# A change to a kernel

A Trainium2 kernel in raw Bass for eight cores. Each change is traced through the code before it is run; then its result is given, and at the end why.

## The inputs

From the reference program:

~~~python
D_MODEL = 1024
BATCH = 1
SEQ = 2048
DEPTH = 1
CHUNK = 64
HEAD_DIM = 64
RMS_EPS = 1e-6
NEG_INF = -1e30
A_HEADS = 8
A_WIDTH = A_HEADS * HEAD_DIM
A_LEFT_CHUNKS = 8
A_BAND = (A_LEFT_CHUNKS + 1) * CHUNK
REL_CLIP = 256
REL_TABLE = 2 * REL_CLIP + 1
B_Q_HEADS = 8
B_KV_HEADS = 2
B_GROUP = B_Q_HEADS // B_KV_HEADS
B_WIDTH = B_Q_HEADS * HEAD_DIM
B_KV_WIDTH = B_KV_HEADS * HEAD_DIM
B_WINDOW = 128
B_WINDOW_CHUNKS = B_WINDOW // CHUNK
B_BAND = B_WINDOW_CHUNKS * CHUNK
N_BRANCHES = 2
IN_WIDTHS = (A_WIDTH, A_WIDTH, A_WIDTH, A_WIDTH,
             B_WIDTH, B_KV_WIDTH, B_KV_WIDTH, B_WIDTH,
             N_BRANCHES * D_MODEL)
IN_COLS = int(sum(IN_WIDTHS))
IN_SPLITS = [int(v) for v in np.cumsum(IN_WIDTHS)[:-1]]
ATTN_SCALE = HEAD_DIM ** -0.5
kernel_name = "hybrid_chunked_relbias_swa_sink_gated"
_drawn_inputs = setup_inputs
def setup_inputs(seed: int = 0) -> dict:
    key = jax.random.key(seed)
    ks = jax.random.split(key, 10)
    f32 = jnp.float32
    x = jax.random.normal(ks[0], (BATCH, SEQ, D_MODEL), f32)
    g_pre = 1.0 + 0.05 * jax.random.normal(ks[1], (DEPTH, D_MODEL), f32)
    w_in = jax.random.normal(ks[2], (DEPTH, D_MODEL, IN_COLS), f32) * D_MODEL ** -0.5
    rel_bias = 0.1 * jax.random.normal(ks[3], (DEPTH, A_HEADS, REL_TABLE), f32)
    sinks = 0.5 * jax.random.normal(ks[4], (DEPTH, B_Q_HEADS), f32)
    w_branch_a = jax.random.normal(ks[5], (DEPTH, A_WIDTH, D_MODEL), f32) * A_WIDTH ** -0.5
    w_branch_b = jax.random.normal(ks[6], (DEPTH, B_WIDTH, D_MODEL), f32) * B_WIDTH ** -0.5
    w_out = jax.random.normal(ks[7], (DEPTH, D_MODEL, D_MODEL), f32) * D_MODEL ** -0.5
    g_post = 1.0 + 0.05 * jax.random.normal(ks[8], (DEPTH, D_MODEL), f32)
    return {"x": x, "g_pre": g_pre, "w_in": w_in, "rel_bias": rel_bias, "sinks": sinks,
            "w_branch_a": w_branch_a, "w_branch_b": w_branch_b, "w_out": w_out,
            "g_post": g_post}
def setup_inputs(seed=0):
    import zlib
    import numpy as np
    out = dict(_drawn_inputs(seed))
    spreads = {}
    factors = {'rel_bias': 2.778, 'sinks': 4.803}
    for name, (base, spread) in spreads.items():
        noise = np.random.default_rng([zlib.crc32(name.encode()), seed]).standard_normal(out[name].shape)
        drawn = base * np.exp(spread * noise) if base else spread * noise
        out[name] = __import__('jax').numpy.asarray(drawn.astype(out[name].dtype))
    for name, factor in factors.items():
        out[name] = (out[name] * factor).astype(out[name].dtype)
    return out
~~~

## The kernel

This version passes the check below. Parts that the changes do not touch are left out, as marked.

~~~python
from contextlib import ExitStack
import concourse.bass as bass
from concourse import mybir
F32 = mybir.dt.float32
F32R = mybir.dt.float32r
BF16 = mybir.dt.bfloat16
ALU = mybir.AluOpType
ACT = mybir.ActivationFunctionType
AX = mybir.AxisListType
NCORES = 8
P = 128
D = 1024
KT = D // P
HD = 64
CHUNK = 64
NH = 8
HP = NH // 2
SEQ = 2048
OWN = SEQ // NCORES
WARM, FILL = 10, 2
HALO = 512
SLAB = HALO + OWN
HALF_SLAB = SLAB // 2
TO, TH, TS = OWN // P, HALO // P, SLAB // P
A_TILES = 5
A_KEYS = A_TILES * P
B_KEYS = 3 * CHUNK
B_SLAB = CHUNK + OWN
REL = 513
REL_ROW = A_KEYS + P
REL_NEAR = REL_ROW - (A_KEYS - 1 - REL // 2)
EPS = 1e-6
STORES = (slice(0, 384), slice(384, 768), slice(768, D))
MASKED = -1e30
FAR = 1e33
MOVED = (1, 3)
STEPS = TO * HP
HALF = D // 2
G_GROUPS = 4
UNIT = 1024
U_VA, U_KB, U_VB, U_KA, U_G, U_M, U_O, UNITS = 0, 4, 5, 6, 26, 42, 50, 58
U_Q = (10, 13, 16, 19)
U_Z = ((12, 15, 18, 21), (22, 23, 24, 25))
SLOTS, RAW_SLOTS = 3, 6
O_ORDER = [(0, 0), (0, 1), (1, 0), (1, 1), (0, 2), (0, 3), (1, 2), (1, 3)]
BANK_COLS = 6
BANK_KB, BANK_VB = 6, 7
BANK_KA = (0, 2, 4, 6)
BANK_Q = (0, 1, 2, 3)
BANK_Z = (6, 4)
BANK_WARM = 7
BANK_G = 6
BANK_PT = (4, 5)
Y0 = 2 * P
def build_program(nc):
    def dram(name, shape, kind="ExternalInput"):
        return nc.dram_tensor(name, shape, F32, kind=kind).ap()
# ... lines 58 to 66 left out
    with ExitStack() as ctx:
        def sb(name, shape, dt=F32):
            at = -(-nc.sbuf_base // 32) * 32
            return ctx.enter_context(nc.sbuf_tensor(name, shape, dt)), at
        def over(name, shape, at, dt=F32):
            return nc.alloc_sbuf_tensor_at(name, shape, dt, offset=at)
        def sem(name):
            return ctx.enter_context(nc.semaphore(name))
        act_hi, _ = sb("act_hi", [P, KT, SLAB], F32R)
        act_lo, _ = sb("act_lo", [P, KT, SLAB], F32R)
        q_hi, q_lo = [a[:, :, 0:HALO].rearrange("p (i j) (b n) -> p i j b n", j=2, b=2) for a in (act_hi, act_lo)]
        mT_hi, mT_lo = act_hi[:, :, 0:OWN], act_lo[:, :, 0:OWN]
        xt, xt_at = sb("xt_raw", [P, KT, SLAB])
        gates = over("gates", [P, TO, G_GROUPS, HALF], xt_at)
        z = over("z", [P, TO, 2, HALF], xt_at + TO * G_GROUPS * HALF * 4)
        k_a, k_a_at = sb("k_a", [P, NH, SLAB], F32R)
        x_sq = over("x_sq", [P, TS, D], k_a_at)
        k_b, _ = sb("k_b", [P, 2, B_SLAB], F32R)
        v_a, v_a_at = sb("v_a", [P, TS, NH * HD])
        m = over("m", [P, TO, D], v_a_at)
        v_b, _ = sb("v_b", [P, TO, 2 * HD])
        v_bh, _ = sb("v_bh", [P, TO, 2 * HD])
        bias, bias_at = sb("bias", [P, NH, A_KEYS])
        kept, _ = sb("kept", [P, NH, len(MOVED), P])
# ... lines 91 to 93 left out
        dist, _ = sb("dist", [P, TO, B_KEYS], BF16)
        pa, pa_at = sb("pa", [P, 2, 2, A_KEYS])
# ... lines 96 to 98 left out
        rstd_cols = over("rstd_cols", [P, SLAB], pb_at)
        side = over("side", [P, TO, HALF], pa_at)
        squares_o = over("squares_o", [P, HALF], pa_at + TO * HALF * 4)
        y, _ = sb("y", [P, 2, P])
        yT_hi, yT_at = sb("yT_hi", [P, KT, OWN], F32R)
        yT_lo, _ = sb("yT_lo", [P, KT, OWN], F32R)
        rel_raw = over("rel_raw", [NH, REL], yT_at)
        rel_row = over("rel_row", [NH, REL_ROW], yT_at + 4 * 520)
        w_raw, _ = sb("w_raw", [P, RAW_SLOTS, UNIT])
        w_hi, _ = sb("w_hi", [P, SLOTS, UNIT], F32R)
        w_lo, _ = sb("w_lo", [P, SLOTS, UNIT], F32R)
        ident, _ = sb("ident", [P, P])
        ones, _ = sb("ones", [P, P])
        small, _ = sb("small_sb", [P, KT + NH + TH + 1])
# ... lines 113 to 116 left out
        nsink, _ = sb("nsink", [P, 2, HP])
        rmax, _ = sb("rmax", [P, 6])
        nmax, _ = sb("nmax", [P, 4])
        rsum, _ = sb("rsum", [P, 2, 4])
        rinv, _ = sb("rinv", [P, 4])
        esink, _ = sb("esink", [P, 2])
        mhalf, _ = sb("mhalf", [P, TS])
        ssx, _ = sb("ssx", [P, TS])
        var, _ = sb("var", [P, TS])
        r0, _ = sb("r0", [P, TS])
        r1, _ = sb("r1", [P, TS])
        rstd, _ = sb("rstd", [P, TS])
        hrstd, _ = sb("hrstd", [P, TO])
        ssq, _ = sb("ssq", [P, 2, TO])
        rstd_o, _ = sb("rstd_o", [P, TO])
        ps = ctx.enter_context(nc.psum_tensor("ps", [P, 8, 512], F32))
        scores = [ps[:, 2 * j:2 * j + 2, :].rearrange("p b n -> p (b n)") for j in range(2)]
        SC_A, SC_B = P, P + A_KEYS
        def as_f32(ap):
            return ap.bitcast(F32)
        def b_thirds(par):
            return pb[:, par, :, :].rearrange("p j n -> p (j n)").rearrange("p (a n) -> p a n", n=P)
        def bank_cols(bank, n):
            return ps[:, bank:bank + 2, :].rearrange("p b n -> p (b n)")[:, 0:n]
        raw_full = [sem(f"raw_full{i}") for i in range(RAW_SLOTS)]
        first_full, first_hi, first_lo = sem("first_full"), sem("first_hi"), sem("first_lo")
        hi_ready, lo_ready, unit_done = sem("hi_ready"), sem("lo_ready"), sem("unit_done")
# ... lines 144 to 156 left out
            sem("va_act"), sem("va_dve"), sem("vb_staged"), sem("vb_turned"), sem("vb_read")
        k_scaled, k_hi, k_done = sem("k_scaled"), sem("k_hi"), sem("k_done")
        q_scaled, q_split, q_done = sem("q_scaled"), sem("q_split"), sem("q_done")
        z_tanh, z_done, gate_read = sem("z_tanh"), sem("z_done"), sem("gate_read")
        qk_done, biased_b, scores_read = sem("qk_done"), sem("biased_b"), sem("scores_read")
        part_max, joint_max = sem("part_max"), sem("joint_max")
        nmax_a, max_b, nmax_b, sink_arg = sem("nmax_a"), sem("max_b"), sem("nmax_b"), sem("sink_arg")
        exp_a, exp_b, exp_sink = sem("exp_a"), sem("exp_b"), sem("exp_sink")
        sum_b, inv_raw, inv_ready = sem("sum_b"), sem("inv_raw"), sem("inv_ready")
        turn = [sem(f"turn{i}") for i in range(4)]
        pt_ready = [sem(f"pt_ready{i}") for i in range(4)]
        pv_done, y_ready, yt_done, yt_hi, yt_read = \
            sem("pv_done"), sem("y_ready"), sem("yt_done"), sem("yt_hi"), sem("yt_read")
        merge_a, merge_b, m_ready, mt_done, mt_hi, mt_lo = \
            [sem(n) for n in ("merge_a", "merge_b", "m_ready", "mt_done", "mt_hi", "mt_lo")]
        row_done, out_sq, weighed, sq_sum, var_o, pow_o, newton_o, added = \
            [sem(n) for n in ("row_done", "out_sq", "weighed", "sq_sum", "var_o", "pow_o", "newton_o", "added")]
        tail_full, stored = sem("tail_full"), sem("stored")
        BIAS_OPS = len(MOVED) + TH + 2
# ... lines 176 to 178 left out
            def load_w(u):
                if u >= RAW_SLOTS:
                    sp.wait_ge(lo_ready, u - RAW_SLOTS + 1)
                sp.dma_start(w_raw[:, u % RAW_SLOTS, :], w_in[u]).then_inc(raw_full[u % RAW_SLOTS], 16)
            def load_x(k):
                sp.dma_start(xt[:, k, :], xt_in[k]).then_inc(x_full[k], 16)
            def halves(region):
                flat = region.rearrange("p n -> (p n)").rearrange("(i p n) -> i p n", i=2, p=P)
                return flat[0], flat[1]
# ... lines 188 to 256 left out
        def _(act):
            def split_hi(u):
                act.wait_ge(raw_full[u % RAW_SLOTS], 16 * (u // RAW_SLOTS + 1))
                if u >= SLOTS:
                    act.wait_ge(unit_done, u - SLOTS + 1)
                act.activation(w_hi[:, u % SLOTS, :], w_raw[:, u % RAW_SLOTS, :], ACT.Copy).then_inc(hi_ready, 1)
            def x_high(k, cols=slice(0, SLAB)):
                act.activation(act_hi[:, k, cols], xt[:, k, cols], ACT.Copy, scale=gpre[:, k:k + 1]).then_inc(x_hi, 1)
            def x_square(tile):
                act.wait_ge(rows_full[tile], 16)
                act.activation(x_sq[:, tile, :], x_sq[:, tile, :], ACT.Square,
                               accum_out=ssx[:, tile:tile + 1]).then_inc(x_squared, 1)
            def k_high(n, dst, src):
                act.wait_ge(k_scaled, n + 1)
                for j in range(2):
                    act.activation(dst(j)[0:HD], src[HD * j:HD * j + HD], ACT.Copy).then_inc(k_hi, 1)
            def v_b_rows():
                act.wait_ge(vb_turned, 1)
                act.wait_ge(consts, 3)
                turned = ps[:, BANK_VB, 0:3 * P].rearrange("p (a n) -> p a n", n=P)
                act.activation(v_b[:, :, :], turned[:, 1:3, :], ACT.Copy).then_inc(vb_read, 1)
                for t in range(TO):
                    for j in range(2):
                        act.activation(v_bh[HD * j:HD * j + HD, t, HD * j:HD * j + HD],
                                       turned[HD * t:HD * t + HD, t, HD * j:HD * j + HD], ACT.Copy).then_inc(vb_read, 1)
            def q_high(hp):
                act.wait_ge(q_scaled, hp + 1)
                src = ps[:, BANK_Q[hp], :].rearrange("p (b n) -> p b n", b=2)
                for j in range(2):
                    for half in range(2):
                        act.activation(q_hi[HD * half:HD * half + HD, hp, j, :, :], src[HD * j:HD * j + HD],
                                       ACT.Copy).then_inc(q_split, 1)
            def z_half(br):
                act.wait_ge(unit_done, U_Z[br][-1] + 1)
                for t in range(TO):
                    act.activation(z[:, t, br, :], ps[:, BANK_Z[br] + t, :], ACT.Tanh, scale=hrstd[:, t:t + 1]).then_inc(z_tanh, 1)
            def gate_half(g):
                act.wait_ge(unit_done, U_G + 4 * g + 4)
                for t in range(TO):
                    act.activation(gates[:, t, g, :], ps[:, BANK_G + t, :], ACT.Tanh, scale=hrstd[:, t:t + 1]).then_inc(gate_read, 1)
            def exps(s):
                par = s % 2
                act.wait_ge(nmax_a, s + 1)
                for j in range(2):
                    act.activation(pa[:, par, j, :], pa[:, par, j, :], ACT.Exp, bias=nmax[:, j:j + 1],
                                   accum_out=rsum[:, par, j:j + 1]).then_inc(exp_a, 1)
                act.wait_ge(nmax_b, s + 1)
                for j in range(2):
                    act.activation(pb[:, par, j, :], pb[:, par, j, :], ACT.Exp, bias=nmax[:, 2 + j:3 + j],
                                   accum_out=rsum[:, par, 2 + j:3 + j]).then_inc(exp_b, 1)
                act.wait_ge(sink_arg, s + 1)
                act.activation(esink[:, :], esink[:, :], ACT.Exp).then_inc(exp_sink, 1)
            def p_turned(s):
                for j in range(2):
                    act.wait_ge(turn[j], s + 1)
                    act.activation(pa[:, s % 2, j, 0:4 * P], ps[:, BANK_PT[j], :], ACT.Copy).then_inc(pt_ready[j], 1)
            def y_high(s):
                hp, t = divmod(s, TO)
                act.wait_ge(yt_done, s + 1)
                act.activation(yT_hi[:, hp::HP, t * P:t * P + P],
                               ps[:, BANK_PT[0], 0:Y0].rearrange("p (b n) -> p b n", b=2), ACT.Copy).then_inc(yt_hi, 1)
            def m_high(c):
                for i in range(2):
                    act.wait_ge(mt_done, 2 * c + i + 1)
                    act.activation(mT_hi[:, 4 * c + 2 * i:4 * c + 2 * i + 2, :],
                                   ps[:, 4 * c + i, :].rearrange("p (k n) -> p k n", k=2), ACT.Copy).then_inc(mt_hi, 1)
            def square(n):
                t, h = divmod(n, 2)
                act.wait_ge(row_done, n + 1)
                if n:
                    act.wait_ge(out_sq, n)
                else:
                    act.wait_ge(m_ready, 2 * TO)
                act.activation(squares_o[:, :], ps[:, 2 * h + t, :], ACT.Square,
                               accum_out=ssq[:, h, t:t + 1]).then_inc(out_sq, 1)
# ... lines 332 to 374 left out
            for u in range(U_Q[0], U_G - 1):
                split_hi(u + 3)
                for hp in range(HP):
                    if u == U_Q[hp] + 1:
                        q_high(hp)
                if u == U_Z[0][-1]:
                    z_half(0)
            exps(0)
            z_half(1)
            for i in range(STEPS):
                if i < STEPS - 1:
                    split_hi(U_G + 2 * i + 2)
# ... lines 387 to 410 left out
        def _(dve):
            def split_lo(u):
                dve.wait_ge(hi_ready, u)
                dve.tensor_tensor(w_lo[:, u % SLOTS, :], w_raw[:, u % RAW_SLOTS, :], as_f32(w_hi[:, u % SLOTS, :]),
                                  ALU.subtract).then_inc(lo_ready, 1)
# ... lines 416 to 425 left out
            def x_low(k):
                dve.wait_ge(x_hi, k + 2)
                dve.scalar_tensor_tensor(out=act_lo[:, k, :], in0=xt[:, k, :], scalar=gpre[:, k:k + 1],
                                         in1=as_f32(act_hi[:, k, :]), op0=ALU.mult, op1=ALU.subtract).then_inc(x_lo, 1)
            def refine(done, n, guess, v, dst):
                t = r1[:, 0:guess.shape[1]]
                dve.scalar_tensor_tensor(out=t, in0=guess, scalar=-0.5, in1=guess, op0=ALU.mult, op1=ALU.mult).then_inc(done, 1)
                dve.wait_ge(done, n + 1)
                dve.tensor_tensor(t, t, v, ALU.mult).then_inc(done, 1)
                dve.wait_ge(done, n + 2)
                dve.scalar_tensor_tensor(out=dst, in0=t, scalar=1.5, in1=guess, op0=ALU.add, op1=ALU.mult).then_inc(done, 1)
                dve.wait_ge(done, n + 3)
            def k_scale(n, cols, c0):
                dve.tensor_tensor(cols, cols, rstd_cols[:, c0:SLAB], ALU.mult).then_inc(k_scaled, 1)
            def k_low(n, dst, src):
                dve.wait_ge(k_hi, 2 * n + 2)
                for j in range(2):
                    o = dve.tensor_tensor(dst(j)[HD:P], src[HD * j:HD * j + HD], as_f32(dst(j)[0:HD]), ALU.subtract)
                o.then_inc(k_done, 1)
            def q_scale(hp):
                cols = ps[:, BANK_Q[hp], :].rearrange("p (b n) -> p b n", b=2)
                dve.wait_ge(unit_done, U_Q[hp] + 2)
                dve.scalar_tensor_tensor(out=cols, in0=cols, scalar=HD ** -0.5,
                                         in1=rstd_cols[:, HALO:SLAB].unsqueeze(1).broadcast_to([P, 2, OWN]),
                                         op0=ALU.mult, op1=ALU.mult).then_inc(q_scaled, 1)
            def q_low(hp):
                src = ps[:, BANK_Q[hp], :].rearrange("p (b n) -> p b n", b=2)
                dve.wait_ge(q_split, 4 * hp + 4)
                for j in range(2):
                    for half in range(2):
                        at = slice(HD * half, HD * half + HD)
                        o = dve.tensor_tensor(q_lo[at, hp, j, :, :], src[HD * j:HD * j + HD],
                                              as_f32(q_hi[at, hp, j, :, :]), ALU.subtract)
                o.then_inc(q_done, 1)
            def z_gate(br):
                for t in range(TO):
                    dve.wait_ge(z_tanh, 2 * br + t + 1)
                    dve.scalar_tensor_tensor(out=z[:, t, br, :], in0=z[:, t, br, :], scalar=1.0,
                                             in1=ps[:, BANK_Z[br] + t, :], op0=ALU.add, op1=ALU.mult).then_inc(z_done, 1)
            def a_tiles(cols):
                return cols.rearrange("p (a n) -> p a n", n=P)
            def softmax_args(s):
                hp, t = divmod(s, TO)
                par = s % 2
                dve.wait_ge(qk_done, s + 1)
                for j in range(2):
                    slope = 2.0 ** (-8.0 / NH * (hp + HP * j + 1))
                    for at, lo, hi in ([(0, 0, B_KEYS)] if j else [(0, CHUNK, B_KEYS), (P, 0, CHUNK)]):
                        o = dve.scalar_tensor_tensor(out=pb[:, par, j, at:at + hi - lo], in0=dist[:, t, lo:hi],
                                                     scalar=-slope, in1=scores[j][:, SC_B + lo:SC_B + hi],
                                                     op0=ALU.mult, op1=ALU.add)
                    o.then_inc(biased_b, 1)
                if t:
                    for j in range(2):
                        dve.tensor_tensor_reduce(a_tiles(pa[:, par, j, :])[:, 0::2, :], a_tiles(scores[j][:, SC_A:SC_A + A_KEYS])[:, 0::2, :],
                                                 a_tiles(bias[:, 2 * hp + j, :])[:, 0::2, :], 1.0, -3e38,
                                                 ALU.add, ALU.max, rmax[:, j:j + 1]).then_inc(part_max, 1)
                        dve.tensor_tensor_reduce(a_tiles(pa[:, par, j, :])[:, 1::2, :], a_tiles(scores[j][:, SC_A:SC_A + A_KEYS])[:, 1::2, :],
                                                 kept[:, 2 * hp + j, :, :], 1.0, -3e38,
                                                 ALU.add, ALU.max, rmax[:, 4 + j:5 + j]).then_inc(scores_read, 1)
                    dve.wait_ge(part_max, 2 * hp + 2)
                    dve.wait_ge(scores_read, 2 * s + 2)
                    dve.tensor_tensor(rmax[:, 0:2], rmax[:, 0:2], rmax[:, 4:6], ALU.max).then_inc(joint_max, 1)
                    dve.wait_ge(joint_max, hp + 1)
                else:
                    for j in range(2):
                        dve.tensor_tensor_reduce(pa[:, par, j, :], scores[j][:, SC_A:SC_A + A_KEYS],
                                                 bias[:, 2 * hp + j, :], 1.0, -3e38,
                                                 ALU.add, ALU.max, rmax[:, j:j + 1]).then_inc(scores_read, 1)
                    dve.wait_ge(scores_read, 2 * s + 2)
                dve.tensor_scalar(nmax[:, 0:2], rmax[:, 0:2], -1.0, None, ALU.mult).then_inc(nmax_a, 1)
                dve.wait_ge(biased_b, 2 * s + 2)
                dve.tensor_reduce(rmax[:, 2:4], pb[:, par, :, :], AX.X, ALU.max).then_inc(max_b, 1)
                dve.wait_ge(max_b, s + 1)
                dve.scalar_tensor_tensor(out=nmax[:, 2:4], in0=rmax[:, 2:4], scalar=-1.0, in1=nsink[:, :, hp],
                                         op0=ALU.mult, op1=ALU.min).then_inc(nmax_b, 1)
                dve.wait_ge(nmax_b, s + 1)
                dve.tensor_tensor(esink[:, :], sink[:, :, hp], nmax[:, 2:4], ALU.add).then_inc(sink_arg, 1)
            def inverse(s):
                t = par = s % TO
                dve.wait_ge(exp_sink, s + 1)
                dve.tensor_tensor(rsum[:, par, 2:4], rsum[:, par, 2:4], esink[:, :], ALU.add).then_inc(sum_b, 1)
                dve.wait_ge(sum_b, s + 1)
                dve.reciprocal(rinv[:, :], rsum[:, par, :]).then_inc(inv_raw, 1)
                dve.wait_ge(inv_raw, s + 1)
                dve.tensor_scalar(rinv[:, :], rinv[:, :], rstd[:, TH + t:TH + t + 1], None, ALU.mult).then_inc(inv_ready, 1)
            def p_turned(s):
                par = s % 2
                dve.wait_ge(turn[2], s + 1)
                dve.tensor_copy(pa[:, par, :, 4 * P:5 * P],
                                ps[:, BANK_PT[0], 0:2 * P].rearrange("p (j n) -> p j n", j=2)).then_inc(pt_ready[2], 1)
                dve.wait_ge(turn[3], s + 1)
                dve.tensor_copy(b_thirds(par), ps[:, BANK_PT[1], 0:3 * P].rearrange("p (a n) -> p a n", n=P))\
                   .then_inc(pt_ready[3], 1)
            def y_gated(s):
                hp, t = divmod(s, TO)
                dve.wait_ge(inv_ready, s + 1)
                dve.wait_ge(pv_done, s + 1)
                for br in range(2):
                    for j in range(2):
                        at = br * P + j * HD
                        o = dve.scalar_tensor_tensor(out=y[:, br, j * HD:j * HD + HD], in0=ps[:, BANK_PT[0], Y0 + at:Y0 + at + HD],
                                                     scalar=rinv[:, 2 * br + j:2 * br + j + 1],
                                                     in1=z[:, t, br, hp * P + j * HD:hp * P + j * HD + HD],
                                                     op0=ALU.mult, op1=ALU.mult)
                o.then_inc(y_ready, 1)
            def y_low(s):
                hp, t = divmod(s, TO)
                dve.wait_ge(yt_hi, s + 1)
                dve.tensor_tensor(yT_lo[:, hp::HP, t * P:t * P + P],
                                  ps[:, BANK_PT[0], 0:Y0].rearrange("p (b n) -> p b n", b=2),
                                  as_f32(yT_hi[:, hp::HP, t * P:t * P + P]), ALU.subtract).then_inc(yt_read, 1)
            def gate_a(c):
                dve.wait_ge(gate_read, 2 * G_GROUPS if c else 3 * TO)
                dve.wait_ge(unit_done, U_M + 4 * c + 3)
                for t in range(TO):
                    dve.scalar_tensor_tensor(out=m[:, t, c * HALF:c * HALF + HALF], in0=gates[:, t, 2 * c, :], scalar=1.0,
                                             in1=ps[:, 4 * c + t, :], op0=ALU.add, op1=ALU.mult).then_inc(merge_a, 1)
            def gate_b(c):
                dve.wait_ge(unit_done, U_M + 4 * c + 4)
                for t in range(TO):
                    dve.scalar_tensor_tensor(out=side[:, t, :], in0=gates[:, t, 2 * c + 1, :], scalar=1.0,
                                             in1=ps[:, 4 * c + 2 + t, :], op0=ALU.add, op1=ALU.mult).then_inc(merge_b, 1)
                for t in range(TO):
                    dve.wait_ge(merge_b, 2 * c + t + 1)
                    dve.tensor_tensor(m[:, t, c * HALF:c * HALF + HALF], m[:, t, c * HALF:c * HALF + HALF],
                                      side[:, t, :], ALU.add).then_inc(m_ready, 1)
            def m_low(c):
                for i in range(2):
                    dve.wait_ge(mt_hi, 2 * c + i + 1)
                    at = slice(4 * c + 2 * i, 4 * c + 2 * i + 2)
                    dve.tensor_tensor(mT_lo[:, at, :], ps[:, 4 * c + i, :].rearrange("p (k n) -> p k n", k=2),
                                      as_f32(mT_hi[:, at, :]), ALU.subtract).then_inc(mt_lo, 1)
            def weigh(h, t):
                dve.wait_ge(out_sq, 2 * t + h + 1)
                dve.scalar_tensor_tensor(out=out_rows[:, t, h * HALF:h * HALF + HALF], in0=ps[:, 2 * h + t, :], scalar=-0.5,
                                         in1=gpost[:, h * HALF:h * HALF + HALF], op0=ALU.mult, op1=ALU.mult).then_inc(weighed, 1)
# ... lines 563 to 609 left out
            for u in range(U_Q[0], U_G - 1):
# ... lines 611 to 614 left out
                for hp in range(HP):
                    if u == U_Q[hp] + 1:
                        q_low(hp)
                if u == U_Z[0][-1]:
                    z_gate(0)
                if u == U_Z[1][1]:
                    dve.wait_ge(bias_ready, BIAS_OPS)
                    dve.wait_ge(dist_ready, 2)
                    dve.wait_ge(nsink_ready, 1)
                    softmax_args(0)
            inverse(0)
            z_gate(1)
            softmax_args(1)
            p_turned(0)
            split_lo(U_G + 2)
# ... lines 630 to 684 left out
        def _(pe):
            def three(out_ap, lhs, rhs, start, stop):
                (lh, ll), (rh, rl) = lhs, rhs
                pe.matmul(out_ap, lh, rh, start=start, stop=False)
                pe.matmul(out_ap, lh, rl, start=False, stop=False)
                return pe.matmul(out_ap, ll, rh, start=False, stop=stop)
            def w_tile(u, k):
                return w_hi[:, u % SLOTS, k * P:k * P + P], w_lo[:, u % SLOTS, k * P:k * P + P]
            def w_row(u, i):
                return (w_hi[:, u % SLOTS, i * HALF:i * HALF + HALF], w_lo[:, u % SLOTS, i * HALF:i * HALF + HALF])
            def x_cols(k, c0, c1=SLAB):
                return act_hi[:, k, c0:c1], act_lo[:, k, c0:c1]
            def x_tile(k, tile):
                return x_cols(k, tile * P, tile * P + P)
            def yT_tile(k, t):
                return yT_hi[:, k, t * P:t * P + P], yT_lo[:, k, t * P:t * P + P]
            def mT_tile(k, t):
                return mT_hi[:, k, t * P:t * P + P], mT_lo[:, k, t * P:t * P + P]
            def row_part(u, quarter, bank, part):
                i, t = divmod(part, TO)
                k = 2 * quarter + i
                mm = three(ps[:, bank + t, :], x_tile(k, TH + t), w_row(u, i), k == 0, k == KT - 1)
                if part == 2 * TO - 1:
                    mm.then_inc(unit_done, 1)
            def gate_part(u, parts):
                g, first = (u - U_G) // 4, (u - U_G) % 4 == 0
                pe.wait_ge(lo_ready, u + 1)
                for part in parts:
                    if first and part < TO and g:
                        pe.wait_ge(gate_read, TO * (g - 1) + part + 1)
                    row_part(u, (u - U_G) % 4, BANK_G, part)
            def scores_of(s):
                hp, t = divmod(s, TO)
                if s:
                    pe.wait_ge(scores_read, 2 * s)
                for j in range(2):
                    for br, head, c0, m0, n in ((0, k_a[:, 2 * hp + j, :], t * P, SC_A, 3 * P),
                                                (0, k_a[:, 2 * hp + j, :], (t + 3) * P, SC_A + 3 * P, 2 * P),
                                                (1, k_b[:, j, :], t * P, SC_B, B_KEYS)):
                        cols = slice(t * P, t * P + P)
                        pe.matmul(scores[j][:, m0:m0 + n], q_hi[:, hp, j, br, cols], head[:, c0:c0 + n],
                                  start=True, stop=False)
                        mm = pe.matmul(scores[j][:, m0:m0 + n], q_lo[:, hp, j, br, cols], head[:, c0:c0 + n],
                                       start=False, stop=True)
                mm.then_inc(qk_done, 1)
            def turn_a(s):
                for j in range(2):
                    pe.wait_ge(exp_a, 2 * s + j + 1)
                    for x in range(4):
                        mm = pe.transpose(ps[:, BANK_PT[j], x * P:x * P + P], pa[:, s % 2, j, x * P:x * P + P], ident[:, :])
                    mm.then_inc(turn[j], 1)
            def turn_rest(s):
                pe.wait_ge(pt_ready[0], s + 1)
                for j in range(2):
                    mm = pe.transpose(ps[:, BANK_PT[0], j * P:j * P + P], pa[:, s % 2, j, 4 * P:5 * P], ident[:, :])
                mm.then_inc(turn[2], 1)
                pe.wait_ge(pt_ready[1], s + 1)
                pe.wait_ge(exp_b, 2 * s + 2)
                for x in range(3):
                    mm = pe.transpose(ps[:, BANK_PT[1], x * P:x * P + P], b_thirds(s % 2)[:, x, :], ident[:, :])
                mm.then_inc(turn[3], 1)
            def values_of(s):
                hp, t = divmod(s, TO)
                pe.wait_ge(pt_ready[2], s + 1)
                for j in range(2):
                    for x in range(A_TILES):
                        pe.matmul(ps[:, BANK_PT[0], Y0 + j * HD:Y0 + j * HD + HD], pa[:, s % 2, j, x * P:x * P + P],
                                  v_a[:, t + x, (2 * hp + j) * HD:(2 * hp + j + 1) * HD],
                                  start=(x == 0), stop=(x == A_TILES - 1))
                pe.wait_ge(pt_ready[3], s + 1)
                pt = b_thirds(s % 2)
                yb = Y0 + 2 * HD
                pe.matmul(ps[:, BANK_PT[0], yb:yb + 2 * HD], pt[:, 1, :], v_bh[:, t, :], start=True, stop=False)
                for j in range(2):
                    mm = pe.matmul(ps[:, BANK_PT[0], yb + j * HD:yb + j * HD + HD], pt[:, 2 * j, :],
                                   v_b[:, t, j * HD:j * HD + HD], start=False, stop=j == 1)
                mm.then_inc(pv_done, 1)
            def turn_y(s):
                pe.wait_ge(y_ready, s + 1)
                for br in range(2):
                    mm = pe.transpose(ps[:, BANK_PT[0], br * P:br * P + P], y[:, br, :], ident[:, :])
                mm.then_inc(yt_done, 1)
            def turn_m(c):
                pe.wait_ge(m_ready, 2 * c + 2)
                for kk in range(4):
                    for t in range(TO):
                        c0 = (kk % 2) * OWN + t * P
                        mm = pe.transpose(ps[:, 4 * c + kk // 2, c0:c0 + P],
                                          m[:, t, (4 * c + kk) * P:(4 * c + kk + 1) * P], ident[:, :])
                    if kk % 2:
                        mm.then_inc(mt_done, 1)
# ... lines 776 to 784 left out
            def out_part(u, t):
                h, pair = O_ORDER[u - U_O]
                for i in range(2):
                    k = 2 * pair + i
                    mm = three(ps[:, 2 * h + t, :], mT_tile(k, t), w_row(u, i), k == 0, k == KT - 1)
                return mm
            def keep_busy(n):
                for i in range(n):
                    pe.matmul(ps[:, BANK_WARM, 0:P], ones[:, :], ones[:, :], start=True, stop=True)
# ... lines 794 to 832 left out
            for n in range(HP):
# ... lines 834 to 845 left out
                if n == 0:
# ... lines 847 to 850 left out
                    mm.then_inc(vb_turned, 1)
            def q_unit(hp, br):
                u = U_Q[hp] + br
                pe.wait_ge(lo_ready, u + 1)
                for k in range(KT):
                    mm = three(ps[:, BANK_Q[hp], br * OWN:br * OWN + OWN], w_tile(u, k), x_cols(k, HALO), k == 0, k == KT - 1)
                mm.then_inc(unit_done, 1)
            def z_unit(br, quarter):
                u = U_Z[br][quarter]
                pe.wait_ge(lo_ready, u + 1)
                for part in range(2 * TO):
                    row_part(u, quarter, BANK_Z[br], part)
            pe.wait_ge(k_done, 2)
            q_unit(0, 0)
            q_unit(0, 1)
            pe.wait_ge(k_done, HP + 1)
            z_unit(0, 0)
            q_unit(1, 0)
            q_unit(1, 1)
            z_unit(0, 1)
            q_unit(2, 0)
            q_unit(2, 1)
            z_unit(0, 2)
            q_unit(3, 0)
            q_unit(3, 1)
            z_unit(0, 3)
            z_unit(1, 0)
            z_unit(1, 1)
            pe.wait_ge(q_done, HP)
            scores_of(0)
            z_unit(1, 2)
            z_unit(1, 3)
            pe.wait_ge(ident_ready, 1)
            pe.wait_ge(z_done, TO)
            for i in range(STEPS):
                ua, ub = U_G + 2 * i, U_G + 2 * i + 1
                last = i == STEPS - 1
                if not last:
                    scores_of(i + 1)
                if last:
                    gate_part(ua, range(2))
                if i:
                    turn_y(i - 1)
                gate_part(ua, range(2, 4) if last else range(4))
                if i:
                    pe.wait_ge(yt_read, i)
                else:
                    pe.wait_ge(z_done, 2 * TO)
                turn_a(i)
                gate_part(ub, range(2))
                turn_rest(i)
                gate_part(ub, range(2, 4))
                values_of(i)
            pe.wait_ge(scores_read, 2 * STEPS)
            for u in range(U_M, U_O):
                if u == U_M:
                    pe.wait_ge(yt_read, STEPS - 2)
                elif u == U_M + 1:
                    turn_y(STEPS - 1)
                elif u == U_M + 2:
                    pe.wait_ge(yt_read, STEPS)
                elif u == U_M + 6:
                    pe.wait_ge(gate_read, TO * G_GROUPS)
                elif u == U_M + 7:
                    turn_m(0)
# ... lines 916 to 932 left out
def lay_out(x, g_pre, w_in, rel_bias, sinks, w_branch_a, w_branch_b, w_out, g_post):
    import numpy as np
    w = w_in[0]
    c_qa, c_ka, c_va, c_za, c_qb, c_kb, c_vb, c_zb, c_g = 0, 512, 1024, 1536, 2048, 2560, 2688, 2816, 3328
    def columns(a):
        return a.reshape(KT, P, P).transpose(1, 0, 2).reshape(P, UNIT)
    def rows(a, pair):
        return a[2 * pair * P:2 * pair * P + 2 * P].reshape(2, P, HALF).transpose(1, 0, 2).reshape(P, UNIT)
    pairs = np.concatenate([np.arange(HD) + (HP * j + i) * HD for i in range(HP) for j in range(2)])
    zb, wb = w[:, c_zb:c_zb + NH * HD][:, pairs], w_branch_b[0][pairs]
    qb = w[:, c_qb:c_qb + NH * HD][:, pairs]
    def halves(block):
        return np.concatenate(np.split(block, 2, axis=1)).reshape(block.shape)
# ... lines 946 to 949 left out
    middle = {}
    for n in range(HP):
        middle[U_Q[n]] = columns(w[:, c_qa + n * P:c_qa + n * P + P])
        middle[U_Q[n] + 1] = columns(qb[:, n * P:n * P + P])
    for br, a in enumerate((w[:, c_za:c_za + HALF], zb)):
        middle.update({U_Z[br][i]: rows(a, i) for i in range(4)})
    units += [middle[u] for u in sorted(middle)]
    for c in (0, D, HALF, D + HALF):
        units += [rows(w[:, c_g + c:c_g + c + HALF], i) for i in range(4)]
# ... lines 959 to 977 left out
def kernel(**inputs):
    import numpy as np
    import concourse.bacc as bacc
    from concourse.bass_utils import run_bass_kernel_spmd
    maps = lay_out(**{name: np.asarray(a) for name, a in inputs.items()})
    nc = bacc.Bacc("TRN2", target_bir_lowering=False, num_devices=1, dynamic_dma_scratch_size=1024)
    build_program(nc)
    r = run_bass_kernel_spmd(nc, maps, core_ids=list(range(NCORES)))
    return np.concatenate([r.results[c]["out"].reshape(OWN, D) for c in range(NCORES)]).reshape(1, SEQ, D)
~~~

## The check

Each version is built for the chip and then run in the instruction-level simulator with its race detector on. The run must end, and the outputs must be finite and agree with the reference within bounds. A version can fail by a data race, a semaphore race, a deadlock, NaN or inf, wrong values, a read of memory that it has not written, or a refusal by the build. The simulator fills memory that was never written with NaN and refuses most reads of bytes that still belong to an earlier tile. The race detector takes semaphore waits and drains, with what follows from them, as order. Queue order serves between TensorE's matmuls and transposes, except in the row-tile case below; on another engine it does not order a compute instruction's write after an earlier compute instruction's read, whatever the distance. It also counts as data races, when nothing orders them, two engines on one PSUM bank and 32-partition quadrant, reads included; two matmuls from different row tiles of one tiling mode into one bank and quadrant; and two Pool instructions in which different Q7 cores both read or both write the same 16 partitions, the cores being counted from each operand's start partition. A wait on an engine's compute instruction covers its earlier compute instructions. Most reads of SBUF or PSUM bytes last written under another tensor's name are refused, padding included.

## Change 1, to the kernel above

~~~diff
--- before.py
+++ after.py
@@ -40,14 +40,14 @@
 UNIT = 1024
 U_VA, U_KB, U_VB, U_KA, U_G, U_M, U_O, UNITS = 0, 4, 5, 6, 26, 42, 50, 58
 U_Q = (10, 13, 16, 19)
-U_Z = ((12, 15, 18, 21), (22, 23, 24, 25))
+U_Z = (12, 15, 18, 21, 22, 23, 24, 25)
 SLOTS, RAW_SLOTS = 3, 6
 O_ORDER = [(0, 0), (0, 1), (1, 0), (1, 1), (0, 2), (0, 3), (1, 2), (1, 3)]
 BANK_COLS = 6
 BANK_KB, BANK_VB = 6, 7
 BANK_KA = (0, 2, 4, 6)
 BANK_Q = (0, 1, 2, 3)
-BANK_Z = (6, 4)
+BANK_Z = (6, 7, 4, 5)
 BANK_WARM = 7
 BANK_G = 6
 BANK_PT = (4, 5)
@@ -78,7 +78,7 @@
         mT_hi, mT_lo = act_hi[:, :, 0:OWN], act_lo[:, :, 0:OWN]
         xt, xt_at = sb("xt_raw", [P, KT, SLAB])
         gates = over("gates", [P, TO, G_GROUPS, HALF], xt_at)
-        z = over("z", [P, TO, 2, HALF], xt_at + TO * G_GROUPS * HALF * 4)
+        zT = over("zT", [P, HP, 2, OWN], xt_at + TO * G_GROUPS * HALF * 4)
         k_a, k_a_at = sb("k_a", [P, NH, SLAB], F32R)
         x_sq = over("x_sq", [P, TS, D], k_a_at)
         k_b, _ = sb("k_b", [P, 2, B_SLAB], F32R)
@@ -100,6 +100,7 @@
         side = over("side", [P, TO, HALF], pa_at)
         squares_o = over("squares_o", [P, HALF], pa_at + TO * HALF * 4)
         y, _ = sb("y", [P, 2, P])
+        share, _ = sb("share", [P, 2, P])
         yT_hi, yT_at = sb("yT_hi", [P, KT, OWN], F32R)
         yT_lo, _ = sb("yT_lo", [P, KT, OWN], F32R)
         rel_raw = over("rel_raw", [NH, REL], yT_at)
@@ -157,16 +158,15 @@
             sem("va_act"), sem("va_dve"), sem("vb_staged"), sem("vb_turned"), sem("vb_read")
         k_scaled, k_hi, k_done = sem("k_scaled"), sem("k_hi"), sem("k_done")
         q_scaled, q_split, q_done = sem("q_scaled"), sem("q_split"), sem("q_done")
-        z_tanh, z_done, gate_read = sem("z_tanh"), sem("z_done"), sem("gate_read")
+        z_scaled, z_tanh, z_done, gate_read = sem("z_scaled"), sem("z_tanh"), sem("z_done"), sem("gate_read")
         qk_done, biased_b, scores_read = sem("qk_done"), sem("biased_b"), sem("scores_read")
         part_max, joint_max = sem("part_max"), sem("joint_max")
         nmax_a, max_b, nmax_b, sink_arg = sem("nmax_a"), sem("max_b"), sem("nmax_b"), sem("sink_arg")
         exp_a, exp_b, exp_sink = sem("exp_a"), sem("exp_b"), sem("exp_sink")
-        sum_b, inv_raw, inv_ready = sem("sum_b"), sem("inv_raw"), sem("inv_ready")
+        sum_b, inv_ready, inv_turned, share_ready = sem("sum_b"), sem("inv_ready"), sem("inv_turned"), sem("share_ready")
         turn = [sem(f"turn{i}") for i in range(4)]
         pt_ready = [sem(f"pt_ready{i}") for i in range(4)]
-        pv_done, y_ready, yt_done, yt_hi, yt_read = \
-            sem("pv_done"), sem("y_ready"), sem("yt_done"), sem("yt_hi"), sem("yt_read")
+        pv_done, y_ready, yt_hi, yt_read = sem("pv_done"), sem("y_ready"), sem("yt_hi"), sem("yt_read")
         merge_a, merge_b, m_ready, mt_done, mt_hi, mt_lo = \
             [sem(n) for n in ("merge_a", "merge_b", "m_ready", "mt_done", "mt_hi", "mt_lo")]
         row_done, out_sq, weighed, sq_sum, var_o, pow_o, newton_o, added = \
@@ -286,10 +286,10 @@
                     for half in range(2):
                         act.activation(q_hi[HD * half:HD * half + HD, hp, j, :, :], src[HD * j:HD * j + HD],
                                        ACT.Copy).then_inc(q_split, 1)
-            def z_half(br):
-                act.wait_ge(unit_done, U_Z[br][-1] + 1)
-                for t in range(TO):
-                    act.activation(z[:, t, br, :], ps[:, BANK_Z[br] + t, :], ACT.Tanh, scale=hrstd[:, t:t + 1]).then_inc(z_tanh, 1)
+            def z_curve(hp):
+                act.wait_ge(z_scaled, hp + 1)
+                act.activation(ps[:, BANK_Z[hp], :].rearrange("p (b n) -> p b n", b=2), zT[:, hp, :, :], ACT.Tanh,
+                               scale=0.5).then_inc(z_tanh, 1)
             def gate_half(g):
                 act.wait_ge(unit_done, U_G + 4 * g + 4)
                 for t in range(TO):
@@ -312,9 +312,8 @@
                     act.activation(pa[:, s % 2, j, 0:4 * P], ps[:, BANK_PT[j], :], ACT.Copy).then_inc(pt_ready[j], 1)
             def y_high(s):
                 hp, t = divmod(s, TO)
-                act.wait_ge(yt_done, s + 1)
-                act.activation(yT_hi[:, hp::HP, t * P:t * P + P],
-                               ps[:, BANK_PT[0], 0:Y0].rearrange("p (b n) -> p b n", b=2), ACT.Copy).then_inc(yt_hi, 1)
+                act.wait_ge(y_ready, s + 1)
+                act.activation(yT_hi[:, hp::HP, t * P:t * P + P], y[:, :, :], ACT.Copy).then_inc(yt_hi, 1)
             def m_high(c):
                 for i in range(2):
                     act.wait_ge(mt_done, 2 * c + i + 1)
@@ -377,10 +376,11 @@
                 for hp in range(HP):
                     if u == U_Q[hp] + 1:
                         q_high(hp)
-                if u == U_Z[0][-1]:
-                    z_half(0)
+                for hp in range(HP - 1):
+                    if u == U_Z[2 * hp + 1]:
+                        z_curve(hp)
             exps(0)
-            z_half(1)
+            z_curve(HP - 1)
             for i in range(STEPS):
                 if i < STEPS - 1:
                     split_hi(U_G + 2 * i + 2)
@@ -457,11 +457,14 @@
                         o = dve.tensor_tensor(q_lo[at, hp, j, :, :], src[HD * j:HD * j + HD],
                                               as_f32(q_hi[at, hp, j, :, :]), ALU.subtract)
                 o.then_inc(q_done, 1)
-            def z_gate(br):
-                for t in range(TO):
-                    dve.wait_ge(z_tanh, 2 * br + t + 1)
-                    dve.scalar_tensor_tensor(out=z[:, t, br, :], in0=z[:, t, br, :], scalar=1.0,
-                                             in1=ps[:, BANK_Z[br] + t, :], op0=ALU.add, op1=ALU.mult).then_inc(z_done, 1)
+            def z_scale(hp):
+                dve.wait_ge(unit_done, U_Z[2 * hp + 1] + 1)
+                dve.tensor_tensor(zT[:, hp, :, :], ps[:, BANK_Z[hp], :].rearrange("p (b n) -> p b n", b=2),
+                                  rstd_cols[:, HALO:SLAB].unsqueeze(1).broadcast_to([P, 2, OWN]), ALU.mult).then_inc(z_scaled, 1)
+            def z_gate(hp):
+                dve.wait_ge(z_tanh, hp + 1)
+                dve.scalar_tensor_tensor(out=zT[:, hp, :, :], in0=ps[:, BANK_Z[hp], :].rearrange("p (b n) -> p b n", b=2),
+                                         scalar=1.0, in1=zT[:, hp, :, :], op0=ALU.add, op1=ALU.mult).then_inc(z_done, 1)
             def a_tiles(cols):
                 return cols.rearrange("p (a n) -> p a n", n=P)
             def softmax_args(s):
@@ -502,13 +505,11 @@
                 dve.wait_ge(nmax_b, s + 1)
                 dve.tensor_tensor(esink[:, :], sink[:, :, hp], nmax[:, 2:4], ALU.add).then_inc(sink_arg, 1)
             def inverse(s):
-                t = par = s % TO
+                par = s % TO
                 dve.wait_ge(exp_sink, s + 1)
                 dve.tensor_tensor(rsum[:, par, 2:4], rsum[:, par, 2:4], esink[:, :], ALU.add).then_inc(sum_b, 1)
                 dve.wait_ge(sum_b, s + 1)
-                dve.reciprocal(rinv[:, :], rsum[:, par, :]).then_inc(inv_raw, 1)
-                dve.wait_ge(inv_raw, s + 1)
-                dve.tensor_scalar(rinv[:, :], rinv[:, :], rstd[:, TH + t:TH + t + 1], None, ALU.mult).then_inc(inv_ready, 1)
+                dve.reciprocal(rinv[:, :], rsum[:, par, :]).then_inc(inv_ready, 1)
             def p_turned(s):
                 par = s % 2
                 dve.wait_ge(turn[2], s + 1)
@@ -519,21 +520,18 @@
                    .then_inc(pt_ready[3], 1)
             def y_gated(s):
                 hp, t = divmod(s, TO)
-                dve.wait_ge(inv_ready, s + 1)
+                dve.wait_ge(inv_turned, s + 1)
+                dve.wait_ge(z_done, hp + 1)
+                dve.tensor_tensor(share[:, :, :], ps[:, BANK_PT[0], 0:Y0].rearrange("p (b n) -> p b n", b=2),
+                                  zT[:, hp, :, t * P:t * P + P], ALU.mult).then_inc(share_ready, 1)
+                dve.wait_ge(share_ready, s + 1)
                 dve.wait_ge(pv_done, s + 1)
-                for br in range(2):
-                    for j in range(2):
-                        at = br * P + j * HD
-                        o = dve.scalar_tensor_tensor(out=y[:, br, j * HD:j * HD + HD], in0=ps[:, BANK_PT[0], Y0 + at:Y0 + at + HD],
-                                                     scalar=rinv[:, 2 * br + j:2 * br + j + 1],
-                                                     in1=z[:, t, br, hp * P + j * HD:hp * P + j * HD + HD],
-                                                     op0=ALU.mult, op1=ALU.mult)
-                o.then_inc(y_ready, 1)
+                dve.tensor_tensor(y[:, :, :], ps[:, BANK_PT[0], Y0:2 * Y0].rearrange("p (b n) -> p b n", b=2),
+                                  share[:, :, :], ALU.mult).then_inc(y_ready, 1)
             def y_low(s):
                 hp, t = divmod(s, TO)
                 dve.wait_ge(yt_hi, s + 1)
-                dve.tensor_tensor(yT_lo[:, hp::HP, t * P:t * P + P],
-                                  ps[:, BANK_PT[0], 0:Y0].rearrange("p (b n) -> p b n", b=2),
+                dve.tensor_tensor(yT_lo[:, hp::HP, t * P:t * P + P], y[:, :, :],
                                   as_f32(yT_hi[:, hp::HP, t * P:t * P + P]), ALU.subtract).then_inc(yt_read, 1)
             def gate_a(c):
                 dve.wait_ge(gate_read, 2 * G_GROUPS if c else 3 * TO)
@@ -615,15 +613,19 @@
                 for hp in range(HP):
                     if u == U_Q[hp] + 1:
                         q_low(hp)
-                if u == U_Z[0][-1]:
-                    z_gate(0)
-                if u == U_Z[1][1]:
+                for hp in range(HP - 1):
+                    if u == U_Z[2 * hp + 1]:
+                        z_scale(hp)
+                    if u == U_Z[2 * hp + 1] + 1:
+                        z_gate(hp)
+                if u == U_Z[5]:
                     dve.wait_ge(bias_ready, BIAS_OPS)
                     dve.wait_ge(dist_ready, 2)
                     dve.wait_ge(nsink_ready, 1)
                     softmax_args(0)
             inverse(0)
-            z_gate(1)
+            z_scale(HP - 1)
+            z_gate(HP - 1)
             softmax_args(1)
             p_turned(0)
             split_lo(U_G + 2)
@@ -743,27 +745,28 @@
                 for x in range(3):
                     mm = pe.transpose(ps[:, BANK_PT[1], x * P:x * P + P], b_thirds(s % 2)[:, x, :], ident[:, :])
                 mm.then_inc(turn[3], 1)
+            def turn_inverse(s):
+                pe.wait_ge(inv_ready, s + 1)
+                pe.wait_ge(pt_ready[2], s + 1)
+                for br in range(2):
+                    mm = pe.transpose(ps[:, BANK_PT[0], br * P:br * P + P],
+                                      rinv[:, 2 * br:2 * br + 2].unsqueeze(2).broadcast_to([P, 2, HD]), ident[:, :])
+                mm.then_inc(inv_turned, 1)
             def values_of(s):
                 hp, t = divmod(s, TO)
-                pe.wait_ge(pt_ready[2], s + 1)
-                for j in range(2):
-                    for x in range(A_TILES):
-                        pe.matmul(ps[:, BANK_PT[0], Y0 + j * HD:Y0 + j * HD + HD], pa[:, s % 2, j, x * P:x * P + P],
-                                  v_a[:, t + x, (2 * hp + j) * HD:(2 * hp + j + 1) * HD],
+                ya, yb = Y0, Y0 + P
+                for x in range(A_TILES):
+                    for j in range(2):
+                        pe.matmul(ps[j * HD:j * HD + HD, BANK_PT[0], ya:ya + P],
+                                  v_a[:, t + x, (2 * hp + j) * HD:(2 * hp + j + 1) * HD], pa[:, s % 2, j, x * P:x * P + P],
                                   start=(x == 0), stop=(x == A_TILES - 1))
                 pe.wait_ge(pt_ready[3], s + 1)
                 pt = b_thirds(s % 2)
-                yb = Y0 + 2 * HD
-                pe.matmul(ps[:, BANK_PT[0], yb:yb + 2 * HD], pt[:, 1, :], v_bh[:, t, :], start=True, stop=False)
-                for j in range(2):
-                    mm = pe.matmul(ps[:, BANK_PT[0], yb + j * HD:yb + j * HD + HD], pt[:, 2 * j, :],
-                                   v_b[:, t, j * HD:j * HD + HD], start=False, stop=j == 1)
+                pe.matmul(ps[:, BANK_PT[0], yb:yb + P], v_bh[:, t, :], pt[:, 1, :], start=True, stop=False)
+                for j in range(2):
+                    mm = pe.matmul(ps[j * HD:j * HD + HD, BANK_PT[0], yb:yb + P], v_b[:, t, j * HD:j * HD + HD],
+                                   pt[:, 2 * j, :], start=False, stop=True)
                 mm.then_inc(pv_done, 1)
-            def turn_y(s):
-                pe.wait_ge(y_ready, s + 1)
-                for br in range(2):
-                    mm = pe.transpose(ps[:, BANK_PT[0], br * P:br * P + P], y[:, br, :], ident[:, :])
-                mm.then_inc(yt_done, 1)
             def turn_m(c):
                 pe.wait_ge(m_ready, 2 * c + 2)
                 for kk in range(4):
@@ -855,58 +858,53 @@
                 for k in range(KT):
                     mm = three(ps[:, BANK_Q[hp], br * OWN:br * OWN + OWN], w_tile(u, k), x_cols(k, HALO), k == 0, k == KT - 1)
                 mm.then_inc(unit_done, 1)
-            def z_unit(br, quarter):
-                u = U_Z[br][quarter]
+            def z_unit(n):
+                u, (hp, br) = U_Z[n], divmod(n, 2)
                 pe.wait_ge(lo_ready, u + 1)
-                for part in range(2 * TO):
-                    row_part(u, quarter, BANK_Z[br], part)
+                for k in range(KT):
+                    mm = three(ps[:, BANK_Z[hp], br * OWN:br * OWN + OWN], w_tile(u, k), x_cols(k, HALO), k == 0, k == KT - 1)
+                mm.then_inc(unit_done, 1)
             pe.wait_ge(k_done, 2)
             q_unit(0, 0)
             q_unit(0, 1)
             pe.wait_ge(k_done, HP + 1)
-            z_unit(0, 0)
+            z_unit(0)
             q_unit(1, 0)
             q_unit(1, 1)
-            z_unit(0, 1)
+            z_unit(1)
             q_unit(2, 0)
             q_unit(2, 1)
-            z_unit(0, 2)
+            z_unit(2)
             q_unit(3, 0)
             q_unit(3, 1)
-            z_unit(0, 3)
-            z_unit(1, 0)
-            z_unit(1, 1)
+            z_unit(3)
+            z_unit(4)
+            z_unit(5)
             pe.wait_ge(q_done, HP)
             scores_of(0)
-            z_unit(1, 2)
-            z_unit(1, 3)
+            z_unit(6)
+            z_unit(7)
             pe.wait_ge(ident_ready, 1)
-            pe.wait_ge(z_done, TO)
+            pe.wait_ge(z_done, 2)
             for i in range(STEPS):
                 ua, ub = U_G + 2 * i, U_G + 2 * i + 1
-                last = i == STEPS - 1
-                if not last:
+                if i < STEPS - 1:
                     scores_of(i + 1)
-                if last:
-                    gate_part(ua, range(2))
+                gate_part(ua, range(4))
                 if i:
-                    turn_y(i - 1)
-                gate_part(ua, range(2, 4) if last else range(4))
-                if i:
-                    pe.wait_ge(yt_read, i)
+                    pe.wait_ge(y_ready, i)
                 else:
-                    pe.wait_ge(z_done, 2 * TO)
+                    pe.wait_ge(z_done, HP)
                 turn_a(i)
                 gate_part(ub, range(2))
                 turn_rest(i)
                 gate_part(ub, range(2, 4))
+                turn_inverse(i)
                 values_of(i)
             pe.wait_ge(scores_read, 2 * STEPS)
             for u in range(U_M, U_O):
                 if u == U_M:
-                    pe.wait_ge(yt_read, STEPS - 2)
-                elif u == U_M + 1:
-                    turn_y(STEPS - 1)
+                    pe.wait_ge(yt_read, STEPS // 2)
                 elif u == U_M + 2:
                     pe.wait_ge(yt_read, STEPS)
                 elif u == U_M + 6:
@@ -951,8 +949,9 @@
     for n in range(HP):
         middle[U_Q[n]] = columns(w[:, c_qa + n * P:c_qa + n * P + P])
         middle[U_Q[n] + 1] = columns(qb[:, n * P:n * P + P])
-    for br, a in enumerate((w[:, c_za:c_za + HALF], zb)):
-        middle.update({U_Z[br][i]: rows(a, i) for i in range(4)})
+    for n, u in enumerate(U_Z):
+        hp, br = divmod(n, 2)
+        middle[u] = columns((w[:, c_za:c_za + HALF], zb)[br][:, hp * P:hp * P + P])
     units += [middle[u] for u in sorted(middle)]
     for c in (0, D, HALF, D + HALF):
         units += [rows(w[:, c_g + c:c_g + c + HALF], i) for i in range(4)]
~~~

### Trace

1. Hunks in diff order.
 - `U_Z` becomes eight unit numbers; `BANK_Z = (6, 7, 4, 5)`, one bank per head pair.
 - `zT` [P,4,2,256] replaces `z` over `xt`; `share` [P,2,P] is added (1 KiB per partition).
 - Semaphores: `z_scaled`, `inv_turned`, `share_ready` added; `inv_raw`, `yt_done` dropped.
 - ACT: `z_curve` writes tanh into PSUM; `y_high` reads `y` in SBUF; the z calls move.
 - DVE: `z_scale`, `z_gate`; `inverse` loses the rstd product; `y_gated` forms `share`, then `y`; `y_low` reads `y`; calls move.
 - PE: `turn_inverse` is new, `values_of` writes transposed results, `turn_y` is gone, `z_unit` is like `q_unit`; the step loop and the waits before the merge change.
 - Host: z weights are laid out by `columns`.

2. Unit numbering. PE order is 10, 11, 12, 13, 14, 15, 16, 17, 18, 19, 20, 21, 22, 23, 24, 25. `z_unit(0)` is 12 and `z_unit(1)` is 15, both into bank 6; `z_unit(7)` is 25 into bank 5. `z_scale(hp)` waits for 16, 22, 24, 26. Each value equals the number of units finished once both halves of the pair are there. The second half's start clears bits over the whole bank, but the first group is already complete and keeps its data.

3. Banks for z. Bank 6 is last held by k_a; `pe.wait_ge(k_done, HP + 1)` stands before `z_unit(0)`. Banks 4 and 5 are first written by units 22 and 24, no earlier than before. `z_curve` writes bank 6 after `z_scaled`, and `z_gate` reads it after `z_tanh`. Gate units need banks 6 and 7: `pe.wait_ge(z_done, 2)` covers pairs 0 and 1. `turn_a(0)` needs 4 and 5: `pe.wait_ge(z_done, HP)` covers them. Each z access is serialized.

4. Does `zT` overwrite live `xt`? It starts at byte 16384 and is 8192 bytes, ending at 24576, the end of `xt`. The first write now comes after unit 15, whose products take all eight k of `act_lo`, made by `x_low` from `xt`. The printed readers of `xt` precede that. Omitted lines cannot be judged.

5. Are `rstd_cols` bytes alive at `z_scale(3)`? They lie over `pb`. `b_thirds` gives 384 floats per parity, so `softmax_args(0)` writes columns 0 to 383. `z_scale` reads 512 to 767, in the parity 1 half. `softmax_args(1)` overwrites that half, but only after `z_gate(3)` waits `z_tanh` 4, which follows `z_scaled` 4. The read is finished, and the name is still `rstd_cols`.

6. Deadlock in the middle section. At DVE u=15, `z_scale(0)` waits for unit 15, the same lag as `q_low`, whose chain needs unit u finished at `U_Q[hp] + 1`. ACT at u=15 waits `z_scaled` 1; DVE at u=16 waits `z_tanh` 1. At u=23, `softmax_args(0)` needs `qk_done` 1, issued by PE after unit 23 and `q_done` 4. After the loops: ACT `exps(0)`, DVE `inverse(0)`, `z_scale(3)`, ACT `z_curve(3)`, DVE `z_gate(3)`. No cycle appears.

7. Arithmetic. Formerly (tanh(rstd z/2)+1)·z, times rstd in `rinv`. Now `zT` holds rstd·z, tanh has scale 0.5, and `rinv` is the bare reciprocal. Same product. The rows of `zT` for pair hp are j*64+d, matching `values_of` outputs at partitions j*HD and the `zb` ordering.

8. `turn_inverse`: the operand `rinv[:, 2*br:2*br+2]` is broadcast to [P,2,64], so transposing gives partition j*64+d the value of head j, column by token. All is fp32 in SBUF, output [128,128] in PSUM. The Trainium skill does not say that a zero step is refused in this operand.

9. `values_of` accumulation. For x=0 the two starts cover partitions 0–63 and 64–127, separate quadrants, so neither clears the other's bits. All contractions use 128 rows, so there are no differing row tiles. The b group starts over all 128 partitions after the a group is complete; its two later matmuls add onto set bits. The sums are right.

10. Reuse of `y`, `share`, `rinv`. `y_low(s)` waits `yt_hi`, which follows `y_ready`, so both operands of the y product have been read. `share_ready` for the next step covers the earlier `y_low`, provided the unseen DVE loop puts `y_low(s)` before `y_gated(s+1)`; the old PE wait on `yt_read` before `turn_a(s+1)` demanded that order. `rinv` is free once `inv_turned` has been awaited in `y_gated(s)`; the old single buffer demanded that `inverse(s+1)` come after it.

11. Bank 4 between `turn_inverse` and `values_of`. Here BANK_PT[0] = 4. PE at s=0: waits `inv_ready` 1 and `pt_ready[2]` 1, two transposes into bank 4 columns 0–255, then `.then_inc(inv_turned, 1)`. Next come ten matmuls of `values_of(0)` into `ps[..., BANK_PT[0], ya:ya + P]`, columns 256–383 of the same bank, with no wait in front of them. DVE at s=0: `dve.wait_ge(inv_turned, s + 1)`, `dve.wait_ge(z_done, hp + 1)`, then a `tensor_tensor` whose in0 is `ps[:, BANK_PT[0], 0:Y0]`, all four quadrants of bank 4.

12. Could some line order that read against the matmuls? `pv_done` is awaited on DVE only after the share product has been issued, so the read may run before the matmuls end. In the other direction PE would have to wait for `share_ready`; the only wait on that semaphore is DVE's own. `pt_ready[3]` on PE comes after the ten a-matmuls, and DVE increments it in `p_turned(s)`, ahead of the share product, so it does not cover the read. `y_ready` is awaited by PE only before the next `turn_a`. Nothing orders them.

13. Do disjoint columns excuse it? The Trainium skill's "PSUM — Partial Sum Buffer" states that TensorE writing and VectorE reading one bank and quadrant collide even at different columns, and that guarding must go by bank and quadrant. The same pair recurs at s=1 through s=7. In the former version `y_gated` touched bank 4 only after `pv_done`.

14. Remaining waits. `turn_a(i)` after `y_ready` i is enough, since `y_high` and `y_low` now read SBUF. The merge waits `yt_read` 4 and then 8; which k tiles it uses is left out.

15. Forecast: the unordered pair in bank 4, the share product against the `values_of` matmuls, exists at every step whatever the timing and is met at s=0. Refusal of the broadcast transpose is only a lesser possibility; values would otherwise agree. A data race is expected.

Verdict before the run: it fails with a data race (chance of passing: 4 in 100).

### Result

The version was refused by the build.

~~~text
AssertionError: matmul: the stationary operand (lhsT) lowers to [[4, 128], [1, 2], [0, 64]], which must be a [K, M] pattern with exactly one free dimension (got 3 dims including the partition dim); slice or rearrange lhsT so its free dims merge (the compiler back end: "RHS AP can only have one free dimension")
  line 983, in kernel: build_program(nc)
  line 686, in build_program: @block.tensor
  line 902, in _: turn_inverse(i)
  line 752, in turn_inverse: mm = pe.transpose(ps[:, BANK_PT[0], br * P:br * P + P],
~~~

## Trying a fix

The build refuses the stationary operand [[4, 128], [1, 2], [0, 64]]. In `turn_inverse`, `rinv[:, 2 * br:2 * br + 2].unsqueeze(2).broadcast_to([P, 2, HD])` gives steps 1 and 0 over counts 2 and 64, which cannot merge into one free dimension; change 1 introduced it. This repair uses 128 real columns per branch. `share` has that shape and is idle until `y_gated` forms its product, so the reciprocal can be spread there without new space. The prior y product must have read `share` first, hence a wait on `y_ready`. Behind the refusal stands the race of trace steps 11 to 13: the share product reads bank 4 during the `values_of` matmuls. Waiting for `pv_done` ahead of both reads closes it.

~~~diff
--- before.py
+++ after.py
@@ -510,5 +510,8 @@
                 dve.tensor_tensor(rsum[:, par, 2:4], rsum[:, par, 2:4], esink[:, :], ALU.add).then_inc(sum_b, 1)
                 dve.wait_ge(sum_b, s + 1)
-                dve.reciprocal(rinv[:, :], rsum[:, par, :]).then_inc(inv_ready, 1)
+                if s:
+                    dve.wait_ge(y_ready, s)
+                dve.reciprocal(share[:, :, :].rearrange("p b n -> p (b n)").rearrange("p (a d) -> p a d", d=HD),
+                               rsum[:, par, :].unsqueeze(2).broadcast_to([P, 4, HD])).then_inc(inv_ready, 1)
             def p_turned(s):
                 par = s % 2
@@ -522,9 +525,9 @@
                 hp, t = divmod(s, TO)
                 dve.wait_ge(inv_turned, s + 1)
+                dve.wait_ge(pv_done, s + 1)
                 dve.wait_ge(z_done, hp + 1)
                 dve.tensor_tensor(share[:, :, :], ps[:, BANK_PT[0], 0:Y0].rearrange("p (b n) -> p b n", b=2),
                                   zT[:, hp, :, t * P:t * P + P], ALU.mult).then_inc(share_ready, 1)
                 dve.wait_ge(share_ready, s + 1)
-                dve.wait_ge(pv_done, s + 1)
                 dve.tensor_tensor(y[:, :, :], ps[:, BANK_PT[0], Y0:2 * Y0].rearrange("p (b n) -> p b n", b=2),
                                   share[:, :, :], ALU.mult).then_inc(y_ready, 1)
@@ -751,5 +754,5 @@
                 for br in range(2):
                     mm = pe.transpose(ps[:, BANK_PT[0], br * P:br * P + P],
-                                      rinv[:, 2 * br:2 * br + 2].unsqueeze(2).broadcast_to([P, 2, HD]), ident[:, :])
+                                      share[:, br, :], ident[:, :])
                 mm.then_inc(inv_turned, 1)
             def values_of(s):
~~~

`share[:, br, :]` has one unit-step free dimension of 128, and each reciprocal fills 64 of its columns. `inv_turned` protects the transpose reads before `share` is overwritten, and `pv_done` ends the matmuls before either read of bank 4. The remaining risks are the left-out DVE loop, which likely puts `inverse(s + 1)` after `y_gated(s)`, and the 64-partition outputs at partition 64, not yet built. Both appear smaller than the chance of success. Chance of passing: 79 in 100.

The patched version passed the check.

The build now accepts the operand and the check passes, so the patch cures the refusal; it was not run on a chip. No run tested the `y_ready` or `pv_done` wait alone, so the race is not confirmed by a message. Moving `pv_done` gives up overlap of the share product with the value matmuls, and makes the `inv_turned` wait redundant. `rinv` stays allocated, unused in the printed lines. The order of the left-out loop was guessed.

## Why change 1 failed

The rule comes from the build's message: the operand that `pe.transpose` turns is checked as lhsT, whose free dimensions have to merge into one. Two dimensions with counts above 1 merge only where the outer step equals the inner step times the inner count, here 64 × 0 = 0. Before the change the printed transposes took stored data such as `y[:, br, :]`, with one free dimension, and `rinv` was read only on the vector engine: whole in `inverse`, and as [P, 1] scalars in `y_gated`.

On a chip. The build refuses this version, so no program exists and nothing reaches a chip.

The trace in hindsight. Step 8 went wrong. It asked only whether a zero step is refused and did not count the free dimensions that the broadcast leaves. The shape [P, 4] and `unsqueeze(2)` were enough for that count. Other transposes in the printed code, such as those of `y[:, br, :]` and `b_thirds(s % 2)[:, x, :]`, suggest the form, though the exact rule is only in the message. Step 15 then ranked refusal as the lesser possibility and forecast a data race, but the build stopped first.

Steps 11 to 13 describe a second fault that the refusal kept from being run. Their reasoning holds on the printed lines and the PSUM page, and step 12's point that `pt_ready[3]` precedes the share product is sound. The patched version puts `pv_done` ahead of both reads of bank 4 in `y_gated`. Up to s = 6 the next writer there, `turn_a(s + 1)`, follows `y_ready`; the lines that write the bank after the last step are left out.

To carry over. When a change feeds a broadcast or sliced view to `pe.transpose` or as a matmul's stationary operand, write out its step and count pairs and check that the free dimensions merge into one. A legal shape does not show this.
